# A change to a kernel

A Trainium2 kernel in raw Bass. Each change is traced through the code before it is run; then its result is given, and at the end why.

## The inputs

From the reference program:

~~~python
D_MODEL = 1024
BATCH = 1
SEQ = 1024
DEPTH = 1
DEC_BATCH = 8
DEC_SEQ = 1
PAST_LEN = 2048
PAGE_SIZE = 128
H_A = 4
HD_A = 64
G_B = 4
CHUNK_B = 128
W_B = 256
H_C = 4
HD_C = 64
DILATED_PAIRS = ((128, 1), (512, 4), (2048, 16))
WINDOW_C = 2048
N_BUCKETS = 32
MAX_DIST = 2048
POOL_WINDOWS = (2, 4, 8, 16)
G_D = 4
C_D = 64
POOL_BUF = 15
N_BRANCH = 4
MIX_W = 256
Q_BLOCK = 128
D_IN = 3 * H_A * HD_A + H_A + 2 * W_B + 3 * H_C * HD_C + G_D * C_D
N_EXPERTS = 16
N_GROUPS = 4
TOP_K = 2
D_EXPERT = 256
ALPHA = (2 * DEPTH) ** 0.25
BETA = (8 * DEPTH) ** -0.25
LN_EPS = 1e-5
NEG_INF = -1e30
kernel_name = 'hybrid_fox_gmlp_dilated_pool_moe_step'
~~~

The reference program's inputs, by name, type and shape:

~~~text
x_prompt: float32 [1, 1024, 1024]
x_sample: float32 [8, 1, 1024]
cache_k_a: float32 [1, 160, 128, 4, 64]
cache_v_a: float32 [1, 160, 128, 4, 64]
cache_logf_a: float32 [1, 160, 128, 4]
state_k_c: float32 [1, 8, 2048, 4, 64]
state_v_c: float32 [1, 8, 2048, 4, 64]
state_pool_d: float32 [1, 8, 15, 256]
page_table: int32 [8, 16]
w_in: float32 [1, 1024, 2308]
b_forget: float32 [1, 4]
sgu_ln_g: float32 [1, 256]
sgu_ln_b: float32 [1, 256]
w_spatial: float32 [1, 4, 128, 128]
b_spatial: float32 [1, 4, 128]
t5_table: float32 [32, 4]
w_pool: float32 [1, 4, 64, 64]
pool_scale: float32 [1, 256]
w_gate: float32 [1, 1024, 4096]
b_gate: float32 [1, 4, 1024]
w_branch: float32 [1, 4, 256, 1024]
w_out: float32 [1, 1024, 1024]
ln1_g: float32 [1, 1024]
ln1_b: float32 [1, 1024]
w_router: float32 [1024, 16]
b_router: float32 [16]
w1: float32 [1, 16, 1024, 256]
w3: float32 [1, 16, 1024, 256]
w2: float32 [1, 16, 256, 1024]
ln2_g: float32 [1, 1024]
ln2_b: float32 [1, 1024]
~~~

## The kernel

This version passes the check below. Parts that the changes do not touch are left out, as marked.

~~~python
import math
from contextlib import ExitStack
import numpy as np
import concourse.bass as bass
from concourse import mybir
F32 = mybir.dt.float32
F32R = mybir.dt.float32r
I32 = mybir.dt.int32
U32 = mybir.dt.uint32
ALU = mybir.AluOpType
ACT = mybir.ActivationFunctionType
AX = mybir.AxisListType
P = 128
D = 1024
KD = D // P
SEQ = 1024
NT = SEQ // P
NB = 8
TOK = SEQ + NB
# ... lines 20 to 22 left out
H = 4
HD = 64
W = 256
NE = 16
# ... lines 27 to 30 left out
NEG = -1e30
SCALE = HD ** -0.5
# ... lines 33 to 35 left out
OVER = (2 * TOK - 2) // P
SLOTS = (NE + OVER) * P
TBW = SEQ + P
WM = D + W
# ... lines 40 to 45 left out
SC = {"qka": 0, "vfa": 512, "qkc": 772, "vpd": 1284}
SW = 1796
def rows(t):
    return P if t < NT else NB
def build(nc, a):
    ctx = ExitStack()
    with ctx:
        names = [0]
        BASE = 16512
        def at(off, shape, dt=F32):
            names[0] += 1
            return ctx.enter_context(placed(nc, f"b{names[0]}_{off}", shape, dt, BASE + off))
        sems = {}
        GOES_ON = {
# ... lines 60 to 67 stand in the diff
            if name not in sems:
                sems[name] = ctx.enter_context(nc.semaphore(name))
            return sems[name]
        def N(name, count):
            return GOES_ON[name][1] + count
        TOKB = KD * TOK * 4
        XT, OT, MT, RING = 0, TOKB, 2 * TOKB, 3 * TOKB
        RINGB = TOKB + 8192
        QK = RING + RINGB
# ... lines 77 to 79 left out
        TMP = BI + 16384
        xT = at(XT, [P, KD, TOK])
        oT = at(OT, [P, 4, 2, TOK])
# ... lines 83 to 98 left out
        s_nat = at(TMP, [P, SW])
        o = TMP + SW * 4
        ident = at(o, [P, P]); o += 512
# ... lines 102 to 108 left out
        faz = at(o, [P, NT + 1, H]); o += 144
# ... lines 110 to 112 left out
        lpre = at(o, [P, NT, H]); o += 128
# ... lines 114 to 125 left out
        kv = at(o, [P, 2, 9, W]); o += 18432
        vo = at(o, [P, NB, W])
        lfg = at(o, [P, NB, 16, H]); o += 2048
        lfs = at(o, [P, 2, NB, 16, H]); o += 4096
# ... lines 130 to 136 stand in the diff
        bC = at(o, [P, 4, H]); o += 64
        bNew = at(o, [P, 1]); o += 32
# ... lines 139 to 141 left out
        dsum = at(o, [P, 32]); o += 128
        drec = at(o, [P, 32]); o += 128
# ... lines 144 to 156 stand in the diff
        sd = at(PSB + 7168, [P, W])
        spool = at(RING + 16384, [P, 16, W])
        ps = ctx.enter_context(nc.psum_tensor("ps", [P, 8, 512], F32))
        def pj_index(chunk, t):
            return PROJECTED.index((chunk, t))
        VFA_DONE = pj_index("vfa", NT - 1) + 1
# ... lines 163 to 165 left out
        OUT_DONE = []
        used = [0, 0]
        for br in range(2):
            for qt, _h in items:
                PT_USES[br].append(tuple(used))
# ... lines 171 to 174 left out
            OUT_DONE.append(used[0])
        OUT_USES = [[PT_USES[br][4 * (qt + 1) + 1][0] + 1 for qt in range(NT - 1)] + [OUT_DONE[br] - 1] for br in range(2)]
        PTC = (OUT_DONE[0], len(items) // 2)
        VD_A = [16 * (b + 1) * (1 + half) for b in range(NB) for half in range(2)]
        def values_c(b):
# ... lines 180 to 186 stand in the diff
        xH, xL = at(RING, [P, KD, TOK], F32R), at(XT, [P, KD, TOK], F32R)
        oH, oL = at(QK, [P, 4, 2, TOK], F32R), at(OT, [P, 4, 2, TOK], F32R)
        wg, wL = at(BI + 4608, [P, 2, WM + 1]), at(BI + 4608, [P, 2, WM + 1], F32R)
        wH = [at(RING + TOKB, [P, WM], F32R), at(PSB, [P, WM], F32R)]
# ... lines 191 to 195 left out
        DX = D + 4
        wo_raw = [at(OT, [P, KD, 512]), at(XT, [P, KD, 512])]
# ... lines 198 to 225 left out
        zeros = at(PSB + 4 * WM + 512, [P, DX // 2])
# ... lines 227 to 230 left out
        for nm, shape, dt in (("before", [P, P], F32), ("ones2", [P, P], F32), ("valid", [P, 9], F32), ("tileno", [P, OVER], F32),
                              ("brow", [P, 16], F32), ("first", [P, 16], F32), ("base", [P, 16], F32), ("token", [P, 9], F32)):
# ... lines 233 to 268 left out
        def emit_sp2(sp):
# ... lines 270 to 284 left out
            for nm in ("before", "valid", "tileno", "first", "base", "token"):
# ... lines 286 to 296 left out
            xs = a["xs"].rearrange("(t p) c -> t p c", p=P)
# ... lines 298 to 310 left out
            def load_w13(m, src):
                half = m % 2
# ... lines 313 to 350 left out
            sp.wait_ge(S("w13l"), N("w13l", 1))
# ... lines 352 to 355 left out
            sp.wait_ge(S("w13l"), N("w13l", 2))
            load_w13(5, a["w13"][2])
            for q in range(NQ):
                if q + 3 < NQ:
                    load_rows(q + 3)
                    src13, src2 = expert(q + 3)
                    for m in (2 * q + 6, 2 * q + 7):
                        sp.wait_ge(S("w13l"), N("w13l", m - 3))
                        load_w13(m, src13)
                if q + 3 < NQ:
                    sp.wait_ge(S("down"), N("down", q + 1))
                    load_w2(q + 3, src2)
            sp.wait_ge(S("w13l"), N("w13l", 2 * NQ))
            sp.wait_ge(S("hid"), N("hid", 2 * NQ))
            sp.dma_start(ln2[:, 0, :], a["ln2_g"].to_broadcast([P, D])).then_inc(S("ln2"), 16)
            sp.dma_start(ln2[:, 1, :], a["ln2_b"].to_broadcast([P, D])).then_inc(S("ln2"), 16)
            for u in range(2):
                sp.wait_ge(S(f"ys{u}"), 16 * (NQ // 2))
            for s in range(NT + 1):
                t = WORDER[s]
                r = rows(t)
                sp.dma_start(acc[0:r, s, 0:D], a["yd"][t * P:t * P + r, :]).then_inc(S(f"yg{s}"), 16)
            for s in range(NT + 1):
# ... lines 379 to 381 left out
                sp.dma_start(dst, acc[0:rows(t), s, 0:D]).then_inc(S("out"), 16)
# ... lines 383 to 385 left out
            for nm in ("out_pool", "out_vc", "out_va", "out_vb"):
                sp.wait_ge(S(nm), 16)
            sp.wait_ge(S("out_lf"), 32)
        def emit_pe2(pe, mm, tr):
            def mm3(out, hi, lo, mhi, mlo, start, stop):
# ... lines 391 to 398 stand in the diff
                        hi, lo = wH[u], wL[:, u, :]
                        for c in range(3):
                            s = ((u + c) % 2) * 2
                            tk = slice(c * CH, (c + 1) * CH)
                            pe.wait_ge(S("mp"), i * 6 + (24 * n + 3 * u + c + 1))
                            for k in range(KD):
# ... lines 405 to 410 stand in the diff
                            m.then_inc(S("mb"), 1)
            def y_half(s, n):
# ... lines 413 to 521 left out
        def emit_act2(act):
# ... lines 523 to 585 left out
            def rows_high(q):
# ... lines 587 to 589 left out
                for half in range(2):
                    act.wait_ge(S("xtr"), N("xtr", 2 * q + half + 1))
                    act.copy(xT_hi[u][:, 4 * half:4 * half + 4, :].rearrange("p k r -> p (k r)"), ps[:, 4 + half, :]
                             ).then_inc(S("xh"), 1)
            def silu(q):
                act.wait_ge(S("hid"), N("hid", 2 * (q + 1)))
                if q >= 2:
                    act.wait_ge(S("h"), N("h", q - 1))
                act.activation(hs[:, q % 2, :], ps[:, q % 2, 0:FE], ACT.Silu).then_inc(S("hs"), 1)
            def h_evict(q):
                act.wait_ge(S("htr"), N("htr", q + 1))
                if q >= 2:
                    act.wait_ge(S("down"), N("down", q - 1))
                act.copy(hT[:, q % 2].rearrange("p f r -> p (f r)"), ps[:, 6 + q % 2, 0:2 * P]).then_inc(S("hT"), 1)
            def out_low(q):
                u = q % 2
                act.wait_ge(S("dna"), N("dna", q + 1))
                act.wait_ge(S("xl"), N("xl", 2 * (q + 1)))
# ... lines 608 to 629 left out
            for s in range(NT + 1):
                r = rows(WORDER[s])
                z = acc[0:r, s, 0:D]
# ... lines 633 to 638 left out
                act.activation(f[:, 1:2], f[:, 0:1], ACT.Copy, scale=-1.0 / D).then_inc(S("sums"), 1)
                act.wait_ge(S("sums"), 3 * s + 2)
                act.activation(junk[0:r, :], z, ACT.Square, bias=f[:, 1:2], accum_out=f[:, 2:3]).then_inc(S("sums"), 1)
# ... lines 642 to 649 stand in the diff
                dve.tensor_copy(wH[g][:], wg[:, g, 0:WM]).then_inc(S("wsplit"), 1)
                dve.wait_ge(S("wsplit"), high_done)
                dve.tensor_tensor(wL[:, g, 0:WM], wg[:, g, 0:WM], wH[g][:].bitcast(F32), ALU.subtract
                                  ).then_inc(S("wsplit"), 1)
            def split_out_weights(k, done):
                raw, hi, lo = (w[:, bass.ds(k, 1), :].rearrange("p a n -> p (a n)") for w in (wo_raw[0], wo_hi[0], wo_lo[0]))
                dve.wait_ge(S("wo0"), 32)
                dve.tensor_copy(hi, raw).then_inc(S("wo0h"), 1)
                dve.wait_ge(S("wo0h"), done)
                dve.tensor_tensor(lo, raw, hi.bitcast(F32), ALU.subtract).then_inc(S("wo0s"), 1)
            def merge_weight(i, n, u, last):
                ch = i * 2 + u
                for c in range(3):
# ... lines 663 to 674 left out
                    if c == 1 and not last:
# ... lines 676 to 681 stand in the diff
                        merge_weight(i, n, u, False)
# ... lines 683 to 687 left out
            dve.sem_inc(S("merged"), 1)
            def merged_low(s):
# ... lines 690 to 693 left out
                dve.tensor_tensor(mL[:, :, t * P:t * P + r], m, mring[:, s % 3, :, 0:r].bitcast(F32), ALU.subtract).then_inc(S("mlo"), 1)
# ... lines 695 to 703 left out
            dve.sem_inc(S("zeroed"), 1)
# ... lines 705 to 710 left out
            def normed(s):
# ... lines 712 to 719 left out
                dve.sem_inc(S("z"), 1)
# ... lines 721 to 727 left out
                dve.wait_ge(S("sd"), s + 2)
# ... lines 729 to 824 left out
                link(dve.tensor_tensor(R["so"][:], inc, R["nt"][:], ALU.subtract))
                link(dve.tensor_scalar(R["so"][:], R["so"][:], float(P), float(NE * P - P), ALU.mult, ALU.add))
# ... lines 827 to 846 left out
            def w13_low(m):
                dve.wait_ge(S("w13h"), N("w13h", m + 1))
                raw, lo, hi = (w[:].rearrange("p k n -> p (k n)") for w in (w13_raw[m % 4], w13_lo[m % 3], w13_hi[m % 3]))
# ... lines 850 to 856 left out
                dve.tensor_scalar(rt["to"][:, q % 8:q % 8 + 1], xg[:, u, D + 3:D + 4], 0.0 if e < NE else rt["unused"][:, e - NE:e - NE + 1],
                                  4096.0, ALU.add, ALU.add)
# ... lines 859 to 939 left out
        def _(sp):
            sp.dma_start(ident[:], a["ident"]).then_inc(S("ident"), 16)
# ... lines 942 to 948 left out
            sp.dma_start(xT[:, :, SEQ:TOK], a["xT"][:, :, SEQ:TOK]).then_inc(S("xs"), 16)
# ... lines 950 to 954 left out
            sp.dma_start(t5[0:NBUCK, :], a["t5_table"]).then_inc(S("tbl"), 16)
            sp.dma_start(oh_rev[:], a["oh_rev"]).then_inc(S("tbl"), 16)
            sp.dma_start(oh_dec[:], a["oh_dec"]).then_inc(S("tbl"), 16)
            sp.dma_start(bfb[:], a["b_forget"].to_broadcast([P, H])).then_inc(S("cst"), 16)
            sp.dma_start(tri_neg[:], a["tri_neg"]).then_inc(S("cst"), 16)
            sp.dma_start(trisA[:], a["tri_after"]).then_inc(S("cst"), 16)
            sp.dma_start(causal[:], a["causal"]).then_inc(S("cst"), 16)
            sp.dma_start(gbB[:, 0, :], a["sgu_ln_g"].to_broadcast([P, W])).then_inc(S("cst"), 16)
            sp.dma_start(gbB[:, 1, :], a["sgu_ln_b"].to_broadcast([P, W])).then_inc(S("cst"), 16)
            sp.dma_start(wsp[:], a["w_spatial"]).then_inc(S("cst"), 16)
            sp.dma_start(trilB[:], a["tril_T"]).then_inc(S("cst"), 16)
            sp.dma_start(bsp[:], a["b_spatial"]).then_inc(S("cst"), 16)
            sp.dma_start(swb[0:NB, 0, :], a["w_spatial_00"].to_broadcast([NB, 4])).then_inc(S("cst"), 16)
            sp.dma_start(swb[0:NB, 1, :], a["b_spatial_0"].to_broadcast([NB, 4])).then_inc(S("cst"), 16)
            sp.dma_start(bNew[:], a["new_mask"]).then_inc(S("cst"), 16)
            sp.dma_start(ptk[:], a["row_group"]).then_inc(S("cst"), 16)
            sp.dma_start(psc[:], a["pool_scale"]).then_inc(S("cst"), 16)
            for b in range(NB):
                sp.dma_start(ptb[:, b:b + 1], a["page_rep"][b].rearrange("(p o) -> p o", o=1)).then_inc(S("cst"), 16)
            load_w(2)
            sp.wait_ge(S("tb_src"), 12)
            sp.dma_start(a["tb_dram"].rearrange("h (p u) -> p h u", p=P), tb_src[:]).then_inc(S("tb_out"), 16)
            def store_nat(chunk, kcol, out, src_out):
                for t in TILE_ORDER[1:]:
                    sp.wait_ge(S("evicted"), pj_index(chunk, t) + 1)
                    sp.dma_start(a[out][t * P:(t + 1) * P, :],
                                 nat[:, t % 2, kcol:kcol + W]).then_inc(S(f"st{t % 2}"), 16)
            def sample_out(chunk, pieces):
                c0, cw = SC[chunk], CHUNKS[chunk][1]
                sp.wait_ge(S("evicted"), pj_index(chunk, NT) + 1)
# ... lines 985 to 994 stand in the diff
            sp.wait_ge(S("lf"), 1)
# ... lines 996 to 1000 left out
            store_nat("qka", W, "k_a_p", None)
            load_w(4)
            sp.wait_ge(S("tb_out"), 16)
            sp.wait_ge(S("pt_free0"), OUT_DONE[0])
            sp.dma_start(bands[:], a["bands"]).then_inc(S("bands"), 16)
            sp.wait_ge(S("wpb0"), 1)
            for g in range(4):
                lo = 64 * (g % 2)
                sp.dma_start(wpb[lo:lo + 64, g // 2, lo:lo + 64], a["w_pool"][g]).then_inc(S("bands"), 16)
            sp.wait_ge(S("sc_free"), 32)
            for h in range(H):
# ... lines 1012 to 1017 stand in the diff
            sp.dma_start(spool[0:NB, 0:15, :], a["state_pool"]).then_inc(S("spool"), 16)
            sp.dma_start(spool[0:NB, 15, :], s_nat[0:NB, 1540:1796]).then_inc(S("spool"), 16)
            sp.wait_ge(S("evicted"), pj_index("vpd", NT - 1) + 1)
            sp.dma_start(a["v_c_p"].rearrange("(t p) w -> p t w", p=P), vp[:, :, 0:W]).then_inc(S("out_vc"), 16)
# ... lines 1022 to 1024 left out
        def _(pe):
# ... lines 1026 to 1028 left out
            def project(chunk, t):
# ... lines 1030 to 1033 left out
                if n == 0:
                    pe.wait_ge(S("xs") if t == NT else S(f"xq{t // 2}"), 16)
                if j >= 2:
                    pe.wait_ge(S("evicted"), j - 1)
# ... lines 1038 to 1044 left out
            pe.wait_ge(S("tbl"), 48)
            pe.wait_ge(S("cleared"), 1)
# ... lines 1047 to 1059 left out
            pe.wait_ge(S("wsp_m"), 4)
# ... lines 1061 to 1180 left out
            def values_a(s):
                b, half = s // 2, s % 2
# ... lines 1183 to 1186 left out
                nr = 8 + half
# ... lines 1188 to 1217 left out
            pe.wait_ge(S("pt_free0"), OUT_DONE[0])
            pe.wait_ge(S("sc_free"), 32)
# ... lines 1220 to 1229 left out
            pe.wait_ge(S("evicted"), 45)
# ... lines 1231 to 1258 left out
            def bias_c():
                pe.wait_ge(S("tb_in"), 64)
                pe.wait_ge(S("oDn"), 6)
                pe.wait_ge(S("so"), 1)
# ... lines 1263 to 1265 left out
                if n == HEADS_C:
                    heads_out(1, 6 + n % 2)
# ... lines 1268 to 1274 stand in the diff
            def evict(chunk, t):
                j = pj_index(chunk, t)
# ... lines 1277 to 1279 left out
                if chunk == "uv":
                    act.activation(uv[0:r, t, :], src, ACT.Gelu_apprx_tanh).then_inc(S("evicted"), 1)
                    return
                if t == NT:
                    cw = CHUNKS[chunk][1]
                    if chunk == "vfa":
                        act.wait_ge(S("cleared"), 2)
                        act.copy(fa[0:r, NT, :], src[:, W:W + H])
                    act.copy(s_nat[0:r, SC[chunk]:SC[chunk] + cw], src[:, 0:cw]).then_inc(S("evicted"), 1)
                    return
                i = TILE_ORDER.index(t)
                if chunk in ("qka", "qkc"):
                    if i >= 3:
                        act.wait_ge(S(f"qk_tr_{chunk}"), i - 2)
                        act.wait_ge(S(f"st{t % 2}"), 16 * (t // 2 + 4 * (chunk == "qkc")))
                    elif chunk == "qkc":
                        act.wait_ge(S("ot"), NT)
                    act.copy(nat[:, t % 2, :], src).then_inc(S("evicted"), 1)
                elif chunk == "vfa":
# ... lines 1299 to 1302 left out
                    act.copy(fa[:, t, :], src[:, W:W + H]).then_inc(S("evicted"), 1)
                else:
                    if i == 1:
                        act.wait_ge(S("pv"), 32)
                        act.wait_ge(S("out_va"), 16)
                    act.copy(vp[:, t, :], src).then_inc(S("evicted"), 1)
# ... lines 1309 to 1311 left out
            act.activation(rs[:], rs2[:], ACT.Sqrt).then_inc(S("sd"), 1)
# ... lines 1313 to 1322 left out
            act.wait_ge(S("faz"), 1)
            act.activation(fae[:], faz[:], ACT.Exp, scale=-1.0).then_inc(S("softplus"), 1)
            act.wait_ge(S("softplus"), 1)
            act.activation(fal[:], fae[:], ACT.Ln, bias=1.0).then_inc(S("softplus"), 1)
            for t in TILE_ORDER[1:]:
                evict("qka", t)
            def values_out(b):
                act.wait_ge(S("dv"), 2 * b + 2)
                act.copy(vo[0:H, b, :], ps[0:H, 2 + b % 2, 0:W]).then_inc(S("vo"), 1)
            def attention(br):
                def weights(n):
                    qt, h = items[n]
                    L = P * (qt + 1)
                    act.wait_ge(S("sc_free"), 32 * br + n + 1)
# ... lines 1337 to 1339 left out
                def blocks(n):
# ... lines 1341 to 1343 left out
                    if n >= 2:
                        act.wait_ge(S("pv"), 32 * br + n - 1)
                    act.copy(p_T[:, n % 2, 0:w], ps[:, 4, 0:w]).then_inc(S("pt_free0"), 1)
                def out_T(qt):
                    act.wait_ge(S("ot"), NT * br + qt + 1)
                    act.copy(oT[:, 2 * br, :, qt * P:(qt + 1) * P],
                             ps[:, 4, 0:2 * P].rearrange("p (f r) -> p f r", f=2)).then_inc(S("pt_free0"), 1)
# ... lines 1351 to 1359 left out
            def values_ready(i):
                for step in SLOTS_A[i]:
                    if step in range(1, 16, 2):
                        values_out(step // 2)
            attention(0)
            for i, t in enumerate(TILE_ORDER):
                if i == 2:
                    act.wait_ge(S("dsh"), 1)
                    act.activation(sA[:], sA[:], ACT.Exp).then_inc(S("dex"), 1)
# ... lines 1369 to 1375 stand in the diff
                values_ready(9 + i)
            for n in range(6):
                f, c = n // 3, n % 3
                act.wait_ge(S("po_mm"), n + 1)
                act.activation(oT[:, 3, f, c * CH:(c + 1) * CH], ps[:, n % 2, 0:CH], ACT.Copy,
                               scale=psc[:, f:f + 1]).then_inc(S("oDn"), 1)
            act.wait_ge(S("oDn"), 6)
            act.sem_inc(S("oD"), 1)
# ... lines 1384 to 1386 left out
        def _(dve):
            n_chain = [0]
            def link(ins):
                n_chain[0] += 1
                ins.then_inc(S("dve_chain"), 1)
                dve.wait_ge(S("dve_chain"), n_chain[0])
            link(dve.memset(t5[NBUCK:NBUCK + 1, :], 1.0))
            dve.sem_inc(S("cleared"), 1)
            link(dve.memset(fa[:], 0.0))
            dve.sem_inc(S("cleared"), 1)
# ... lines 1397 to 1400 left out
            dve.sem_inc(S("cleared"), 1)
            dve.wait_ge(S("cst"), 16 * 22)
# ... lines 1403 to 1405 left out
            dve.sem_inc(S("idx"), 1)
            for g in range(4):
                dve.tensor_tensor(wsp[:, g, :], wsp[:, g, :], trilB[:], ALU.mult).then_inc(S("wsp_m"), 1)
            for i, t in enumerate(TILE_ORDER):
                r = rows(t)
                dve.wait_ge(S("evicted"), i + 1)
# ... lines 1412 to 1416 left out
            dve.wait_ge(S("sd"), 1)
# ... lines 1418 to 1424 left out
            dve.sem_inc(S("v_done"), 1)
# ... lines 1426 to 1434 left out
            def to_oT(n_branch, sem_in, sem_out):
                for t in range(NT + 1):
                    r = rows(t)
                    dve.wait_ge(S(sem_in), t + 1)
                    dst = oT[:, n_branch, :, t * P:t * P + r] if n_branch is not None else dT[:, :, t * P:t * P + r]
                    dve.tensor_copy(dst, ps[:, 4 + t % 2, 0:2 * P].rearrange("p (f r) -> p f r", f=2)[:, :, 0:r]
                                    ).then_inc(S(sem_out), 1)
# ... lines 1442 to 1448 stand in the diff
            cur = 0
            for d in (1, 2, 4, 8):
# ... lines 1451 to 1454 left out
            assert cur == 0
            dve.tensor_tensor(ltot[:].rearrange("p (b h) -> p b h", b=NB), lfs[:, 0, :, 0, :], lfg[:, :, 0, :],
# ... lines 1457 to 1474 stand in the diff
                    t = TILE_ORDER[i]
                    dve.wait_ge(S(f"qk_tr_{chunk}"), i)
                    if i == 1 and chunk == "qka":
                        dve.wait_ge(S("out_vb"), 16)
                        link(dve.memset(qT[64:P], 0.0))
                    src = ps[:, 4 + t % 2, :].rearrange("p (f r) -> p f r", f=4)
                    for h in range(2):
                        dve.tensor_scalar(q_of(br, h)[64 * h:64 * h + 64, :, t * P:(t + 1) * P], src[64 * h:64 * h + 64, 0:2, :],
                                          SCALE, None, ALU.mult)
                    link(dve.tensor_copy(kT[:, :, t * P:(t + 1) * P], src[:, 2:4, :]))
                    dve.sem_inc(S(f"qkT_{chunk}"), 1)
            dve.wait_ge(S("evicted"), VFA_DONE)
            fz = fa[:].rearrange("p t h -> p t h")
            link(dve.tensor_tensor(fz, fz, bfb[:].rearrange("p (o h) -> p o h", o=1).to_broadcast([P, NT + 1, H]), ALU.add))
            link(dve.tensor_scalar(faz[:], fa[:], -1.0, None, ALU.mult))
            dve.tensor_tensor(faz[:], faz[:], fa[:], ALU.max).then_inc(S("faz"), 1)
            dve.wait_ge(S("softplus"), 2)
            link(dve.scalar_tensor_tensor(lf[:], fa[:], 0.0, fal[:], ALU.min, ALU.subtract))
            dve.sem_inc(S("lf"), 1)
            link(dve.memset(lpre[:, 0, :], 0.0))
# ... lines 1495 to 1507 stand in the diff
                dve.wait_ge(S("heads"), N("heads", br + 1))
                for f in range(2):
                    for hh in range(2):
                        src = ps[64 * hh:64 * hh + 64, bank, 384 + 16 * f:400 + 16 * f].rearrange("p (b h) -> p b h", h=2)[:, :, hh]
                        m = dve.tensor_copy(oT[64 * hh:64 * hh + 64, 2 * br, f, SEQ:TOK], src)
                link(m)
                dve.sem_inc(S("so"), 1)
            def attention(br, bias_of, side):
                def shifted(n):
# ... lines 1517 to 1520 left out
                    dve.tensor_tensor_reduce(out=p_sb[:, n % 2, 0:L], in0=src, in1=bias_of(h, qt), scale=-1.0,
                                             scalar=3.0e38, op0=ALU.add, op1=ALU.min,
                                             accum_out=am[:, n % 4:n % 4 + 1]).then_inc(S("sc_free"), 1)
                def blocks(n):
                    qt, h = items[n]
                    if qt >= 4:
                        dve.wait_ge(S("pt1"), PT_USES[br][n][1] + 1)
                        if n >= 2:
                            dve.wait_ge(S("pv"), 32 * br + n - 1)
                        w = P * (qt + 1) - 512
                        dve.tensor_copy(p_T[:, n % 2, 512:512 + w], ps[:, 5, 0:w]).then_inc(S("pt_free1"), 1)
                def norm(n):
# ... lines 1533 to 1535 left out
                    dve.wait_ge(S("pv"), 32 * br + n + 1)
# ... lines 1537 to 1541 left out
                    if br and n in VALUES_C:
                        dve.tensor_copy(vo[0:H, VALUES_C[n], :], ps[0:H, 6 + n % 2, P:P + W]).then_inc(S("vo"), 1)
# ... lines 1544 to 1548 left out
                shifted(1)
                for n in range(32):
# ... lines 1551 to 1564 stand in the diff
            dve.wait_ge(S("lsuf"), 1)
            link(dve.tensor_tensor(ltot[:], ps[:, 6, 0:32], lgb[:], ALU.add))
            dve.sem_inc(S("ba"), 1)
# ... lines 1568 to 1576 stand in the diff
                mxv = mx[:, 0:32].rearrange("p (b h) -> p b h", b=NB)
                dve.tensor_reduce(mxv, v, AX.X, ALU.max).then_inc(S("dmx"), 1)
                dve.wait_ge(S("dmx_tr"), br + 1)
                dve.tensor_reduce(mcol[0:32, :], ps[0:32, 6, 0:P], AX.X, ALU.max).then_inc(S("dmc"), 1)
# ... lines 1581 to 1583 left out
                dve.tensor_tensor(s[:], s[:], mb, ALU.subtract).then_inc(S("dsh"), 1)
                dve.wait_ge(S("dex"), br + 1)
                dve.tensor_reduce(dsum[:].rearrange("p (b h) -> p b h", b=NB), v, AX.X, ALU.add).then_inc(S("dsum"), 1)
# ... lines 1587 to 1589 left out
                between()
                rb = drec[:].rearrange("p (b o h) -> p b o h", b=NB, o=1).to_broadcast([P, NB, n, H])
# ... lines 1592 to 1602 stand in the diff
            dve.wait_ge(S("spool"), 32)
            for g, w in enumerate(WINDOWS):
                v = spool[0:NB, 16 - w:16, 64 * g:64 * g + 64].rearrange("p w c -> p c w")
                link(dve.tensor_reduce(sd[0:NB, 64 * g:64 * g + 64], v, AX.X, ALU.add))
                link(dve.scalar_tensor_tensor(sd[0:NB, 64 * g:64 * g + 64], sd[0:NB, 64 * g:64 * g + 64], 1.0 / w,
                                              spool[0:NB, 15, 64 * g:64 * g + 64], ALU.mult, ALU.subtract))
# ... lines 1609 to 1613 left out
            dve.sem_inc(S("dn"), 1)
            to_oT(None, "d_tr", "dT")
            decode_out(0, 6)
# ... lines 1617 to 1631 stand in the diff
            def gather(dst, src, index, sem):
                return pool.indirect_dma_start(dst, None, src, bass.IndirectOffsetOnAxis(index, 0)).then_inc(S(sem), 16)
# ... lines 1634 to 1653 stand in the diff
                    pool.dma_start(v[:, n, :], a["state_v"][b, PAST - w:PAST:d, :]).then_inc(S(f"vc{b % 4}"), 16)
                pool.dma_start(v[0:1, 3, :], a["s_dram"][b:b + 1, 1284:1284 + W]).then_inc(S(f"vc{b % 4}"), 16)
            def load_q(n, b, lo):
                if n >= 2:
# ... lines 1658 to 1712 stand in the diff
        def __enter__(self):
# ... lines 1714 to 1757 left out
OUTS = {"y_p": (SEQ, D), "y_s": (NB, D), "k_a_p": (SEQ, W), "v_a_p": (SEQ, W), "lf_p": (SEQ, H), "k_a_s": (NB, W),
        "v_a_s": (NB, W), "lf_s": (NB, H), "k_c_p": (SEQ, W), "v_c_p": (SEQ, W), "k_c_s": (NB, W), "v_c_s": (NB, W),
        "pool_p": (15, W), "pd_s": (NB, W), "vb_s": (NB, W)}
SHAPES = {"y_p": (1, SEQ, D), "y_s": (NB, 1, D), "k_a_p": (1, 1, NT, P, H, HD), "v_a_p": (1, 1, NT, P, H, HD),
# ... lines 1762 to 1768 stand in the diff
    x = np.concatenate([v["x_prompt"].reshape(SEQ, D), v["x_sample"].reshape(NB, D)])
# ... lines 1770 to 1774 left out
    arrays = {
        "x": x, "xT": split_k(np.ascontiguousarray(x.T)), "w_in": split_k(v["w_in"][0]),
        "w_merge": np.concatenate([wg, wb, bg], -1).reshape(4 * KD, P, WM + 1), "w_out": split_k(v["w_out"][0]), "w_router": split_k(v["w_router"]),
        "w13": w13.reshape(NE, P, -1), "w2": v["w2"][0].reshape(NE, 2, P, D).transpose(0, 2, 1, 3).reshape(NE, P, -1),
# ... lines 1779 to 1803 left out
~~~

## The check

Each version is built for the chip and then run in the instruction-level simulator with its race detector on. The run must end, and the outputs must be finite and agree with the reference within bounds. A version can fail by a data race, a semaphore race, a deadlock, NaN or inf, wrong values, a read of memory that it has not written, or a refusal by the build. The simulator fills memory that was never written with NaN and refuses most reads of bytes that still belong to an earlier tile.

## Change 1, to the kernel above

~~~diff
--- before.py
+++ after.py
@@ -60,8 +60,9 @@
             "hid": ("sc", 64), "h": ("sc_free", 64), "hs": ("ex", 64), "htr": ("pv", 64), "hT": ("evicted", 45),
             "xtr": ("proj", 45), "xh": ("pt0", 64), "xl": ("ks", 24), "w13h": ("kq", 24), "w13l": ("dv", 24),
             "dna": ("tb_mm", 13), "down": ("tb_src", 13), "ya": ("obT", 9), "yb": ("dT", 9),
-            "kc0": ("kdma0", 128), "kc1": ("kdma1", 256), "vc0": ("vdma0", 128), "vc1": ("lfg", 128), "vc2": ("vdma1", 256),
-            "vc3": ("qd0", 128), "vo": ("lpre", 1), "heads": ("ltot", 1),
+            "kc0": ("kdma0", 128), "kc1": ("kdma1", 128), "self": ("wsp_m", 4), "selfs": ("tbl", 48), "selfd0": ("ident", 16), "selfd1": ("cst", 352),
+            "vc0": ("vdma0", 128), "vc1": ("lfg", 128), "vc2": ("vdma1", 256),
+            "vc3": ("qd0", 128), "os": ("softplus", 2), "oh": ("faz", 1), "vo": ("lpre", 1), "heads": ("ltot", 1),
         }
         def S(name):
             name = GOES_ON.get(name, (name, 0))[0]
@@ -130,7 +131,7 @@
         qb = at(o, [P, 2, W]); o += 2048
         sA = at(o, [P, NB, 17, H]); o += 2176
         sC = at(o, [P, NB, 4, H]); o += 512
-        kc = at(RING + TOKB, [P, 2, 4, W])
+        kc = at(RING + TOKB, [P, 2, 3, W])
         idx = at(o, [P, NB, 4], U32); o += 128
         ptb = at(o, [P, NB], I32); o += 32
         ptk = at(o, [P, 4]); o += 16
@@ -144,13 +145,15 @@
         ltot = at(o, [P, 32]); o += 128
         trisA = at(o, [P, P]); o += 512
         ones = at(o, [P, P]); o += 512
+        tri_neg = at(o, [P, P]); o += 512
+        ones_neg = at(o, [P, P]); o += 512
+        selfs = at(o, [P, 2, H]); o += 32
         assert o <= RING, (o, RING)
+        kq = [at(OT + (2 + u) * (TOKB // 4), [P, 8, W]) for u in range(2)]
         oh_rev = at(OT, [NBUCK + 1, TBW])
         tb_src = at(OT + 4608, [P, 4, TBW])
         oh_dec = at(OT + 23040, [NBUCK + 1, 4, P])
         t5 = at(OT + 25088, [NBUCK + 1, H])
-        tri_neg = at(OT + 25600, [P, P])
-        ones_neg = at(OT + 26112, [P, P])
         bands = at(PSB, [P, 4, 3, P])
         wpb = at(PSB + 6144, [P, 2, P])
         dT = at(RING, [P, 2, TOK])
@@ -180,7 +183,7 @@
             return kv[:, b // 2 % 2, 4 * (b % 2):4 * (b % 2) + 4, :]
         SLOTS_A = {i: ["top", "spread", "total"][i:i + 1] if i < 3 else [i - 3] for i in range(18)}
         for i, step in enumerate(("top_c", "spread_c", "total_c")):
-            SLOTS_A[12 + i].append(step)
+            SLOTS_A[13 + i].append(step)
         SLOTS_A[17].append(15)
         VALUES_C = {3 + 2 * b: b for b in range(NB)}
         HEADS_C = 22
@@ -391,8 +394,9 @@
                 mm(out, hi, mhi, start=start, stop=False)
                 mm(out, hi, mlo, start=False, stop=False)
                 return mm(out, lo, mhi, start=False, stop=stop)
-            pe.wait_ge(S("so"), 3)
             for n in range(4):
+                if n:
+                    pe.wait_ge(S("os"), N("os", n))
                 with pe.Fori(0, KD // 2) as i:
                     for u in range(2):
                         pe.wait_ge(S("wsplit"), i * 4 + (16 * n + 2 * u + 2))
@@ -405,6 +409,8 @@
                                 w = slice(k * P, (k + 1) * P)
                                 m = mm3(ps[:, s, 0:CH], hi[:, w], lo[:, w], xH[:, k, tk], xL[:, k, tk], k == 0, k == KD - 1)
                             m.then_inc(S("mg"), 1)
+                            if n == 0:
+                                pe.wait_ge(S("so"), 3)
                             for f in range(2):
                                 w = slice(D + f * P, D + (f + 1) * P)
                                 m = mm3(ps[:, s + 1, 0:CH], hi[:, w], lo[:, w], oH[:, n, f, tk], oL[:, n, f, tk], f == 0, f == 1)
@@ -642,8 +648,6 @@
                 act.wait_ge(S("sums"), 3 * s + 3)
                 act.activation(f[:, 3:4], f[:, 2:3], ACT.Sqrt, scale=1.0 / D, bias=epsb[0:r, :]).then_inc(S("sd"), 1)
         def emit_dve2(dve, link):
-            link(dve.memset(zeros[:], 0.0))
-            dve.sem_inc(S("zeroed"), 1)
             dve.sem_inc(S("mp"), 2)
             def split_weights(g, wait, high_done):
                 dve.wait_ge(S(f"wg{g}"), wait)
@@ -676,6 +680,12 @@
                         split_weights(1 - u, i * 16 + 16 * (4 * n + u + 1), i * 4 + (16 * n + 2 * u + 3))
                 dve.sem_inc(S("merge_free"), 1)
             split_weights(0, 16, 1)
+            dve.wait_ge(S("out_vc"), 16)
+            link(dve.tensor_copy(oH[:, 0], oT[:, 0]))
+            link(dve.tensor_tensor(oL[:, 0], oT[:, 0], oH[:, 0].bitcast(F32), ALU.subtract))
+            dve.sem_inc(S("so"), 1)
+            link(dve.memset(zeros[:], 0.0))
+            dve.sem_inc(S("zeroed"), 1)
             for n in range(4):
                 with dve.Fori(0, KD // 2 - (n == 3)) as i:
                     for u in range(2):
@@ -985,10 +995,17 @@
                 sp.dma_start(a["s_dram"][:, c0:c0 + cw], s_nat[0:NB, c0:c0 + cw]).then_inc(S(f"sd_{chunk}"), 16)
                 for out, lo in pieces:
                     sp.dma_start(a[out], s_nat[0:NB, lo:lo + W]).then_inc(S("out"), 16)
+            def self_scores(br, to):
+                sp.wait_ge(S("self"), N("self", br + 1))
+                there = a["self_dram"][br:br + 1, :]
+                sp.dma_start(there.rearrange("o (b h) -> (o b) h", h=H), selfs[0:NB, br, :]).then_inc(S("selfs"), 16)
+                sp.wait_ge(S("selfs"), N("selfs", 16 * (br + 1)))
+                sp.dma_start(to, there.rearrange("o (b h) -> o b h", h=H)).then_inc(S(f"selfd{br}"), 16)
             sp.wait_ge(S("v_done"), 1)
             sp.dma_start(a["vb_s"], uv[0:NB, NT, W:2 * W]).then_inc(S("out_vb"), 16)
             sample_out("vfa", [("v_a_s", 512)])
             sample_out("qka", [("k_a_s", 256)])
+            self_scores(0, sA[0:1, :, 16, :])
             load_w(3)
             sp.wait_ge(S("evicted"), pj_index("vfa", NT - 1) + 1)
             sp.dma_start(a["v_a_p"].rearrange("(t p) w -> p t w", p=P), va[:]).then_inc(S("out_va"), 16)
@@ -1012,6 +1029,7 @@
                 src = a["tb_dram"][h, P - 1:P - 1 + P * (TBW - 1)].rearrange("(p u) -> p u", u=TBW - 1)[:, 0:SEQ]
                 sp.dma_start(tb[:, h, :], src).then_inc(S("tb_in"), 16)
             sample_out("qkc", [("k_c_s", 1028)])
+            self_scores(1, sC[0:1, :, 3, :])
             store_nat("qkc", W, "k_c_p", None)
             sample_out("vpd", [("v_c_s", 1284), ("pd_s", 1540)])
             sp.wait_ge(S("proj"), 36)
@@ -1268,7 +1286,6 @@
             attention(1, bias_c, lambda k, h: vp[:, k, h * 64:h * 64 + 64], side_c)
             pe.wait_ge(S("on"), 64)
             pe.wait_ge(S("pt_free0"), OUT_DONE[1])
-            pe.sem_inc(S("merge_free"), 2)
             emit_pe2(pe, mm, tr)
         @block.scalar
         def _(act):
@@ -1369,7 +1386,7 @@
                 evict("qkc", t)
                 values_ready(i)
             for i, t in enumerate(TILE_ORDER):
-                if i == 5:
+                if i == 6:
                     act.wait_ge(S("dsh"), 2)
                     act.activation(sC[:], sC[:], ACT.Exp).then_inc(S("dex"), 1)
                 evict("vpd", t)
@@ -1442,7 +1459,13 @@
             dve.wait_ge(S("tb_out"), 16)
             to_oT(1, "ob_tr", "obT")
             link(dve.memset(oT[0:64, 0, :, 0:SEQ], 0.0))
-            link(dve.memset(oT[0:64, 2, :, 0:SEQ], 0.0))
+            link(dve.memset(sA[:, :, 16, :], NEG))
+            def self_score(br, lo):
+                link(dve.tensor_tensor(sd[0:NB, :], s_nat[0:NB, lo:lo + W], s_nat[0:NB, lo + W:lo + 2 * W], ALU.mult))
+                link(dve.tensor_reduce(selfs[0:NB, br, :], sd[0:NB, :].rearrange("p (h d) -> p h d", h=H), AX.X, ALU.add))
+                dve.sem_inc(S("self"), 1)
+            dve.wait_ge(S("evicted"), pj_index("qka", NT) + 1)
+            self_score(0, 0)
             dve.wait_ge(S("lfg"), 16 * NB)
             link(dve.memset(lfs[:, :, :, 15, :], 0.0))
             link(dve.tensor_copy(lfs[:, 0, :, 0:15, :], lfg[:, :, 1:16, :]))
@@ -1457,18 +1480,15 @@
                               ALU.add).then_inc(S("ltot"), 1)
             def key_sums(s):
                 b, half = s // 2, s % 2
-                nr = 8 + half
                 dve.wait_ge(S("kq"), s + 1)
-                dve.tensor_reduce(sA[:, b, half * 8:half * 8 + nr, :],
-                                  kv[:, half, 0:nr, :].rearrange("p r (h d) -> p r h d", h=H),
+                dve.tensor_reduce(sA[:, b, half * 8:half * 8 + 8, :], kq[half][:].rearrange("p r (h d) -> p r h d", h=H),
                                   AX.X, ALU.add).then_inc(S("ks"), 1)
             def key_sums_c(b):
                 dve.wait_ge(S("kq"), 16 + b + 1)
-                dve.tensor_reduce(sC[:, b, :, :], kc[:, b % 2].rearrange("p r (h d) -> p r h d", h=H),
+                dve.tensor_reduce(sC[:, b, 0:3, :], kc[:, b % 2].rearrange("p r (h d) -> p r h d", h=H),
                                   AX.X, ALU.add).then_inc(S("ks"), 1)
-            key_sums(0)
-            key_sums(1)
-            key_sums(2)
+            for i in range(5):
+                key_sums(i)
             def qk_evict(chunk, first=1, last=8):
                 br = ("qka", "qkc").index(chunk)
                 for i in range(first, last + 1):
@@ -1495,13 +1515,12 @@
             for t in range(1, NT):
                 link(dve.tensor_tensor(lpre[:, t, :], lpre[:, t - 1, :], lf[:, t - 1, :], ALU.add))
             dve.sem_inc(S("lpre"), 1)
-            key_sums(3)
+            key_sums(5)
+            key_sums(6)
             for i in range(1, 9):
                 qk_evict("qka", i, i)
-                key_sums(3 + i)
+                key_sums(6 + i)
             for n in range(8):
-                if n in (2, 6):
-                    key_sums(12 + n // 4)
                 dve.wait_ge(S("fb_mm"), n + 1)
                 dve.tensor_copy(fb[:, n // 2, (n % 2) * 512:(n % 2) * 512 + 512], ps[:, 6 + n % 2, :]).then_inc(S("fb"), 1)
             def decode_out(br, bank):
@@ -1551,14 +1570,19 @@
                     blocks(n)
                     if n + 2 < 32:
                         shifted(n + 2)
+                        if br and n + 2 == 31:
+                            dve.wait_ge(S("sc_free"), 64)
+                            dve.sem_inc(S("merge_free"), 2)
                     norm(n)
                     side(n)
             def side_a(n):
-                if n in (1, 3):
-                    key_sums(14 + n // 2)
+                if n == 1:
+                    key_sums(15)
             attention(0, lambda h, qt: fb[:, h, 0:P * (qt + 1)], side_a)
-            link(dve.memset(kc[:, :, 3, :], 0.0))
-            dve.sem_inc(S("cleared"), 1)
+            link(dve.memset(oT[0:64, 2, :, 0:SEQ], 0.0))
+            link(dve.memset(sC[:, :, 3, :], 0.0))
+            dve.wait_ge(S("evicted"), pj_index("qkc", NT) + 1)
+            self_score(1, SC["qkc"])
             link(dve.memset(wpb[:], 0.0))
             dve.sem_inc(S("wpb0"), 1)
             dve.wait_ge(S("lgb"), 16)
@@ -1568,9 +1592,10 @@
             link(dve.tensor_tensor(lfs[:, 0], lfs[:, 0],
                                    ltot[:].rearrange("p (b o h) -> p b o h", b=NB, o=1).to_broadcast([P, NB, 16, H]), ALU.add))
             dve.wait_ge(S("ks"), 16)
+            dve.wait_ge(S("selfd0"), N("selfd0", 16))
             s16 = sA[:, :, 0:16, :]
             link(dve.scalar_tensor_tensor(s16, s16, SCALE, lfs[:, 0], ALU.mult, ALU.add))
-            link(dve.tensor_scalar(sA[:, :, 16, :], sA[:, :, 16, :], SCALE, bNew[:, 0:1], ALU.mult, ALU.add))
+            link(dve.tensor_scalar(sA[:, :, 16, :], sA[:, :, 16, :], SCALE, None, ALU.mult))
             def decode_softmax(br, s, before_total, between):
                 n = s.shape[2]
                 v = s[:].rearrange("p b r h -> p b h r")
@@ -1592,11 +1617,14 @@
                 dve.tensor_tensor(s[:], s[:], rb, ALU.mult).then_inc(S("dp"), 1)
             decode_softmax(0, sA, lambda: qk_evict("qkc", 1, 1), lambda: None)
             qk_evict("qkc", 2, 2)
-            for i in range(3, 7):
-                key_sums_c(2 * i - 6)
-                key_sums_c(2 * i - 5)
+            key_sums_c(0)
+            key_sums_c(1)
+            qk_evict("qkc", 3, 3)
+            for i in range(4, 9):
                 qk_evict("qkc", i, i)
-            qk_evict("qkc", 7, 8)
+                key_sums_c(i - 2)
+            key_sums_c(7)
+            dve.wait_ge(S("selfd1"), N("selfd1", 16))
             link(dve.tensor_scalar(sC[:], sC[:], SCALE, None, ALU.mult))
             link(dve.tensor_tensor(sC[:], sC[:], bC[:].rearrange("p (o r) h -> p o r h", o=1).to_broadcast([P, NB, 4, H]), ALU.add))
             decode_softmax(1, sC, lambda: None, lambda: None)
@@ -1617,15 +1645,8 @@
             def split_x(k):
                 link(dve.tensor_copy(xH[:, k, :], xT[:, k, :]))
                 dve.tensor_tensor(xL[:, k, :], xT[:, k, :], xH[:, k, :].bitcast(F32), ALU.subtract)
-            def split_o(lo, hi):
-                link(dve.tensor_copy(oH[:, :, :, lo:hi], oT[:, :, :, lo:hi]))
-                link(dve.tensor_tensor(oL[:, :, :, lo:hi], oT[:, :, :, lo:hi], oH[:, :, :, lo:hi].bitcast(F32), ALU.subtract))
             attention(1, lambda h, qt: tb[:, h, SEQ - P - P * qt:SEQ],
                       lambda n: split_x(n // 3) if n < 24 and n % 3 == 1 else None)
-            dve.wait_ge(S("pt_free0"), OUT_DONE[1])
-            dve.wait_ge(S("out_vc"), 16)
-            split_o(0, TOK)
-            dve.sem_inc(S("so"), 1)
             emit_dve2(dve, link)
         @block.gpsimd
         def _(pool):
@@ -1634,20 +1655,17 @@
             pool.wait_ge(S("idx"), 1)
             for b in range(NB):
                 gather(lfg[:, b].rearrange("p r h -> p (r h)"), a["cache_lf"], idx[:, b, 2:3], "lfg")
-            def load_a(s, which):
+            def load_keys(s):
                 b, half = s // 2, s % 2
-                gather(kv[:, half, 0:8, :].rearrange("p r w -> p (r w)"), a[f"cache_{which}"],
-                       idx[:, b, half:half + 1], f"{which}dma{half}")
+                gather(kv[:, half, 0:8, :].rearrange("p r w -> p (r w)"), a["cache_k"], idx[:, b, half:half + 1], f"kdma{half}")
+            def load_values(s):
+                b, half = s // 2, s % 2
+                gather(kv[:, half, 0:8, :].rearrange("p r w -> p (r w)"), a["cache_v"], idx[:, b, half:half + 1], f"vdma{half}")
                 if half:
-                    if which == "k" and b == 0:
-                        pool.wait_ge(S("sd_qka"), 16)
-                    lo = 256 if which == "k" else 512
-                    pool.dma_start(kv[0:1, 1, 8, :], a["s_dram"][b:b + 1, lo:lo + W]).then_inc(S(f"{which}dma1"), 16)
+                    pool.dma_start(kv[0:1, 1, 8, :], a["s_dram"][b:b + 1, 512:512 + W]).then_inc(S("vdma1"), 16)
             def keys_c(b):
                 for n, (w, d) in enumerate(DILATED):
                     pool.dma_start(kc[:, b % 2, n, :], a["state_k"][b, PAST - w:PAST:d, :]).then_inc(S(f"kc{b % 2}"), 16)
-            def new_key_c(b):
-                pool.dma_start(kc[0:1, b % 2, 3, :], a["s_dram"][b:b + 1, 1028:1028 + W]).then_inc(S(f"kc{b % 2}"), 16)
             def load_values_c(b):
                 v = values_c(b)
                 for n, (w, d) in enumerate(DILATED):
@@ -1658,55 +1676,63 @@
                     pool.wait_ge(S("kq"), 2 * (n - 1) if n <= NB + 1 else 16 + n - 1 - NB)
                 pool.dma_start(qb[:, n % 2, :], a["s_dram"][b:b + 1, lo:lo + W].to_broadcast([P, W])
                                ).then_inc(S(f"qd{n % 2}"), 16)
-            def times_q(k, r, n):
+            def times_q(out, k, r, n):
                 q = qb[:, n % 2, :].rearrange("p (o w) -> p o w", o=1).to_broadcast([P, r, W])
-                pool.tensor_tensor(k, k, q, ALU.mult).then_inc(S("kq"), 1)
-            pool.wait_ge(S("cleared"), 3)
-            load_a(0, "k")
-            load_a(1, "k")
+                pool.tensor_tensor(out, k, q, ALU.mult).then_inc(S("kq"), 1)
+            load_keys(0)
+            load_keys(1)
+            pool.wait_ge(S("sd_qka"), 16)
             load_q(0, 0, 0)
+            pool.wait_ge(S("tb_out"), 16)
             for s in range(16):
                 b, half = s // 2, s % 2
                 if half == 0 and b + 1 < NB:
                     load_q(b + 1, b + 1, 0)
                 pool.wait_ge(S(f"qd{b % 2}"), 16 * (b // 2 + 1))
-                pool.wait_ge(S(f"kdma{half}"), 16 * (b + 1) * (1 + half))
-                times_q(kv[:, half, 0:8 + half, :], 8 + half, b)
+                pool.wait_ge(S(f"kdma{half}"), 16 * (b + 1))
+                if s >= 2:
+                    pool.wait_ge(S("ks"), s - 1)
+                times_q(kq[half][:], kv[:, half, 0:8, :], 8, b)
                 if s + 2 < 16:
-                    pool.wait_ge(S("ks"), s + 1)
-                    load_a(s + 2, "k")
+                    pool.wait_ge(S("kq"), s + 1)
+                    load_keys(s + 2)
             pool.wait_ge(S("sd_vfa"), 16)
-            for s in range(2):
-                pool.wait_ge(S("ks"), 15 + s)
-                load_a(s, "v")
-            def next_values(s):
+            pool.wait_ge(S("cleared"), 3)
+            pool.wait_ge(S("kq"), 16)
+            load_values(0)
+            load_values(1)
+            def key_step_c(b):
+                if b + 1 < NB:
+                    load_q(NB + b + 1, b + 1, SC["qkc"])
+                pool.wait_ge(S(f"qd{b % 2}"), 64 + 16 * (b // 2 + 1))
+                pool.wait_ge(S(f"kc{b % 2}"), N(f"kc{b % 2}", 48 * (b // 2 + 1)))
+                times_q(kc[:, b % 2], kc[:, b % 2], 3, NB + b)
+            pool.wait_ge(S("pv"), 32)
+            keys_c(0)
+            keys_c(1)
+            pool.wait_ge(S("sd_qkc"), 16)
+            load_q(NB, 0, SC["qkc"])
+            key_step_c(0)
+            key_step_c(1)
+            for s in range(2, 16):
                 pool.wait_ge(S("dv"), s - 1)
-                load_a(s, "v")
-            pool.wait_ge(S("cleared"), 4)
-            for b in range(2):
-                keys_c(b)
-            pool.wait_ge(S("sd_qkc"), 16)
-            load_q(NB, 0, 772)
-            for b in range(2):
-                new_key_c(b)
-            for b in range(NB):
-                if b + 1 < NB:
-                    load_q(NB + b + 1, b + 1, 772)
-                pool.wait_ge(S(f"qd{b % 2}"), 64 + 16 * (b // 2 + 1))
-                pool.wait_ge(S(f"kc{b % 2}"), N(f"kc{b % 2}", 64 * (b // 2 + 1)))
-                times_q(kc[:, b % 2], 4, NB + b)
-                if b + 2 < NB:
-                    pool.wait_ge(S("ks"), 16 + b + 1)
-                    keys_c(b + 2)
-                    new_key_c(b + 2)
-                if b in (4, 6):
-                    next_values(b // 2)
-            for s in range(4, 16):
-                next_values(s)
+                load_values(s)
+                if s < NB:
+                    pool.wait_ge(S("ks"), 16 + s - 1)
+                    keys_c(s)
+                    key_step_c(s)
             pool.wait_ge(S("sd_vpd"), 16)
             for b in range(NB):
                 pool.wait_ge(S("dv"), 15 + b // 2 if b < 4 else 16 + b - 3)
                 load_values_c(b)
+            pool.wait_ge(S("so"), 2)
+            pool.wait_ge(S("pv"), 64)
+            pool.wait_ge(S("pt_free0"), OUT_DONE[1])
+            pool.wait_ge(S("out_vc"), 16)
+            for n in range(1, 4):
+                pool.tensor_copy(oH[:, n], oT[:, n]).then_inc(S("oh"), 1)
+                pool.wait_ge(S("oh"), N("oh", n))
+                pool.tensor_tensor(oL[:, n], oT[:, n], oH[:, n].bitcast(F32), ALU.subtract).then_inc(S("os"), 1)
             emit_pool2(pool)
 def placed(nc, name, shape, dt, offset):
     class _C:
@@ -1762,7 +1788,7 @@
           "lf_p": (1, 1, NT, P, H), "k_a_s": (1, NB, 1, H, HD), "v_a_s": (1, NB, 1, H, HD), "lf_s": (1, NB, 1, H),
           "k_c_p": (1, 1, SEQ, H, HD), "v_c_p": (1, 1, SEQ, H, HD), "k_c_s": (1, NB, 1, H, HD),
           "v_c_s": (1, NB, 1, H, HD), "pool_p": (1, 1, 15, W), "pd_s": (1, NB, 1, W), "vb_s": (1, NB, 1, W)}
-SCRATCH = {"s_dram": ((NB, SW), F32), "tb_dram": ((H, P * TBW), F32), "xs": ((SLOTS, D + 4), F32),
+SCRATCH = {"s_dram": ((NB, SW), F32), "self_dram": ((2, NB * H), F32), "tb_dram": ((H, P * TBW), F32), "xs": ((SLOTS, D + 4), F32),
            "yd": ((TOK, D), F32)}
 def lay_out(v):
     v = {k: np.asarray(x) for k, x in v.items()}
~~~

### Trace

1. Hunks in order.
- GOES_ON: `kc1` base 256→128; new aliases `self`, `selfs`, `selfd0`, `selfd1`, `os`, `oh`.
- `kc` shrinks to 3 rows; `kq` (two buffers over oT branches 2, 3) is new; `tri_neg`, `ones_neg` move; `selfs` is new; +1056 bytes of `o`.
- `SLOTS_A`: C softmax steps move to slots 13 to 15; Act's C exponential moves to i == 6.
- PE merge: `so` wait moves inside, `os` waits added; PE's `merge_free` +2 goes to DVE.
- `emit_dve2`: `zeros` memset moves later; branch 0 split enters.
- SP `self_scores`, DVE `self_score`, memsets of sA row 16 (NEG) and sC row 3 (0.0).
- `key_sums` reordered; the memset of oT branch 2 moves after `attention(0)`.
- Pool: keys, values and C keys reordered; branches 1 to 3 of oH/oL split there. `self_dram` scratch.

2. Alias counts. kdma1 now receives 8 gathers (b = 0..7), 128, equal to the new `kc1` base; kdma0 also 128. vdma1 keeps a gather and a row per b: 16·2·8 = 256. `cst` has 14 single loads and 8 page loads: 22·16 = 352, matching `selfd1`. `wsp_m` ends at 4, `tbl` at 48, `ident` at 16, `softplus` at 2, `faz` at 1. Could a late increment satisfy an early wait? `self` follows DVE's `to_oT(1, "ob_tr", "obT")`, which waits for PE transposes that follow PE's early waits; `os` and `oh` come after pv 64. Consistent.

3. `kq` extent. TOKB = 8·1032·4 = 33024, a quarter is 8256. kq[0] is OT+16512..24704, kq[1] OT+24768..32960; each 8·256·4 = 8192. Old tenants are tb_src (4608..23040), oh_dec (23040..25088), t5 (25088..25104), and tri_neg/ones_neg, now moved. Pool waits `tb_out` 16, so tb_src has been read. oh_dec and t5 are PE operands, which tb_out alone does not cover. Pool's product also waits qd0, hence `sd_qka`, hence the evicted qka sample projection. PE starts the table work with `pe.wait_ge(S("tbl"), 48)` near the head; the exact place of its last table matmul is left out. If it precedes that projection, in-order matmul completion covers it. No printed line contradicts this.

4. A keys by count. s = 0, 1 write kq[0], kq[1]. s = 2 waits ks 1, the reduction of s = 0; s = 15 waits ks 14, that of s = 13. `load_keys(s + 2)` waits kq s+1, so the product has read kv first. Gather waits are 16·(b+1), one gather per half. DVE reduces 0..4, then 5, 6, then 7..14 through `key_sums(6 + i)`, then 15 in `side_a(1)`: sixteen, matching `ks` 16. Is any skipped or out of order? No.

5. Do oT branches 2 and 3 collide with kq? The branch 2 memset now follows `attention(0)`, after key 15. The qkc evictions follow that memset. Act writes branch 3 only after `po_mm`, which depends on later work. Branch 0 (0..8256) and branch 1 (..16512) are disjoint from kq. No live overlap.

6. Self scores. s_nat columns 0/256 and 772/1028 are q/k of A and C under `lo`, `lo + W`; each read follows the sample eviction. selfs[0:8, br] is written, then `self` rises, SP stores 32 floats to `self_dram`, waits `selfs` for the full 16, and reads back to sA[0:1, :, 16, :], shape [1, 8, 4]. The Trainium skill's DMA page requires that semaphore wait between a DMA write and a DMA reading it; it is present. The NEG memset is linked before `self` rises, so DMA writes partition 0 after it. Partitions 1 and up become NEG·SCALE = −1.25e29, finite, whose exponential is 0. For C the added mask stays finite. DVE waits `selfd0` 32 and `selfd1` 368 before reading. `sd` lies at PSB+7168, just past wpb (6144+1024), so the bands loads miss it; whether something else occupied it early is left out.

7. Can SP blocking in `self_scores` deadlock? Call 0 blocks before `load_w(3)`; DVE reaches `self_score(0)` after `to_oT(1)`, needing uv work and the sample projection of earlier chunks. Call 1 needs `self_score(1)`, which waits the qkc sample eviction, first in Act's qkc loop and before SP's nat stores matter. DVE raises `wpb0` after it, while SP waits `wpb0` earlier than `sample_out("qkc")`; the score reads s_nat directly, not a DMA, so no cycle.

8. C keys. kc is now 2·3·256·4 = 6144 bytes, and DMA fills it after pv 32. The old guard was DVE's end of `attention(0)`, itself past pv 32. The tenant of that place is left out; p_T is 8192 bytes wide at most and is read by PE, which pv would free. Row 3 is absent from kc, and sC row 3 has its own writer. kc waits are 48·(b//2+1), three loads each. load_q: n = 8 waits 14, n = 9 waits 16, n = 10 waits 17, n = 15 waits 22; each is the last use of its qb half.

9. Pool's interleaving against DVE and PE. Products C0 and C1 need no dv. At s = 2 Pool waits dv 1, which slot 3 gives (step 0), then ks 17, then C2. DVE does C0, C1 before evict 3 and asks for C2 after evict 4, when PE can already pass slot 3. At s = 5: dv 4 (slot 6), ks 20, that is C3, done after evict 5. Key 7: dv 6 (slot 8), ks 22, that is C5 after evict 7; DVE asks for C7 after evict 8. Softmax C starts at slot 13. Its spread at slot 14 precedes Act's exponential at i == 6, before Act's slot 15, where total_c stands. No circular wait.

10. vo shares its offset with lfg, lfs and qb (2048+4096+2048 = 8192), so vo[6], vo[7] lie on qb. Could Act write them while Pool reads q? dv 14 comes at slot 16, after PE's top_c at 13, which needs DVE past kq 24. Closed. Values row 8 keeps zeros off partition 0: Pool waits `cleared` 3, and keys write rows 0:8 only.

11. `merge_free`. DVE signals after sc_free 64, once shifted(31), the last printed reader of tb at BI, is complete. wg at BI+4608 may then load. Whether the hidden loader also fills another place on this signal is left out; that is the riskiest unseen part.

12. Output split. DVE converts oT branch 0 after norm(31) has waited pv 64 and after out_vc; oH[:, 0] is QK..+8256. Branch 0 was finished in the A phase. Pool waits so 2 (the second decode_out), pv 64, pt_free0 OUT_DONE[1] (last out_T, later on Act than oDn), and out_vc. It then writes oH[:, 1..3], waits its own `oh`, and subtracts in place. All operands are SBUF, legal for GpSimd. PE waits so 3 before branch 0 and `os` 2+n before branch n. The earlier xH/xL reads now rest on `wsplit`, incremented later on DVE's strict FIFO than split_x. `pe.wait_ge(S("on"), 64)` still guards PSUM.

13. Space. From kv the printed items total 18432+8192+2176+512+128+32+16+64+32+256+128+1024+1056 = 32048. The start and several items are left out, so the total against RING cannot be formed.

14. Nothing printed fails. The riskiest new access is kq over oh_dec and oT, closed by `sd_qka`, `tb_out` and the late memset; the earlier `merge_free` and the hidden space remain doubts. The forecast is a pass.

Verdict before the run: it passes the check (chance of passing: 69 in 100).

### Result

The version failed with a data race.

~~~text
RaceCondition: Single-core race (core 0)
READ(b46_94848_94) without proper synchronization with prior op WRITE(b46_94848_94) which is DVE instruction #346, but this READ is only synchronized with DVE instructions through #345.
Prior Instruction I-9355 : DVE TensorReduce wait:S[kq]>=23 out=[dt.float32@b46_94848_94_set+96:[[128, 128], [1, 12]]] in=[dt.float32@b47_132096_95_set:[[1536, 128], [64, 12], [1, 64]]] op=AluOpType.add axis=AxisListType.X  update:S[ks]++1
Current Instruction I-9359 : DVE TensorScalarPtr wait:S[cst]>=368 out=[dt.float32@b46_94848_94_set:[[128, 128], [1, 128]]] in=[dt.float32@b46_94848_94_set:[[128, 128], [1, 128]], 0.125] op0=AluOpType.mult reverse0=False op1=AluOpType.bypass reverse1=False apply_transpose=False is_tensor_scalar_addr=False is_scalar_tensor_tensor=False is_tensor_tensor_scan=False negate_second_output=False  update:S[dve_chain]++1
~~~

## Trying a fix

The message's prior write is `key_sums_c(6)`: its wait is `kq` 16+6+1 = 23, and its output starts at element 6·16 = 96 of `sC`. The current instruction, scaling all of `sC`, waits only `cst` 368, the alias of `selfd1` 16. That count covers the self-score DMA, not DVE's own reductions. Formerly `qk_evict("qkc", 7, 8)` followed `key_sums_c(7)`, and its linked copies ordered every reduction before the scaling. The new loop's `key_sums_c(i - 2)` puts reduction 6 after eviction 8, and 7 follows, so no link covers either. DVE queue order does not make such a read safe. A repair must wait for both reductions: `ks` 16+8 = 24, just before the scaling. Branch A already waits `ks` 16.

~~~diff
--- before.py
+++ after.py
@@ -1625,4 +1625,5 @@
                 key_sums_c(i - 2)
             key_sums_c(7)
+            dve.wait_ge(S("ks"), 24)
             dve.wait_ge(S("selfd1"), N("selfd1", 16))
             link(dve.tensor_scalar(sC[:], sC[:], SCALE, None, ALU.mult))
~~~

Sixteen A reductions and eight C reductions raise `ks` to exactly 24, so the new wait can end and covers the writes of reductions 6 and 7 before `sC` is scaled. The alias `xl` starts at 24, and its work comes after this point. No memory or further count changes. What remains is a fault hidden behind the first: the output split, the earlier `merge_free` and left-out lines have not yet been shown clean, but the printed waits cover them. Chance of passing: 80 in 100.

The patched version passed the check.

The run confirms that the order was missing and that waiting for `ks` 24 supplies it; the patched version was not run on a chip. The patch cures the fault and gives up no part of the change: it adds one wait and moves no instruction. "its work comes after this point" is a guess, because the lines that raise `xl` are left out; "the printed waits cover them" likewise cannot be said of left-out lines.

## Why change 1 failed

The deciding rule, from the Trainium skill's VectorE page, is that queue order alone does not make a VectorE read of an earlier VectorE write safe.

That page measures stale same-engine reads without a semaphore, and says one intervening DVE op removes them. The pair that the message names has `key_sums_c(7)` between. Back-to-back `key_sums_c(7)` and the scaling stay exposed, but whether columns 112 to 123 come back stale is not run, so harm on a chip is unclear.

The trace in hindsight. Step 6 fell short: "DVE waits `selfd0` 32 and `selfd1` 368 before reading" is true, but for sC the step checked only the writers of row 3, the memset and the DMA. It took no account of the reductions that write rows 0 to 2. Step 9 followed the reordered calls up to "DVE asks for C7 after evict 8", but asked only whether Pool, PE and DVE could progress, never what orders C6 and C7 before the scaling.

The printed code shows the gap: `key_sums_c` ends in `.then_inc(S("ks"), 1)` without `link`. Branch A has `dve.wait_ge(S("ks"), 16)` in the matching place, the count that step 4 names; branch C had no counterpart until the patched version. Step 14's "Nothing printed fails" is therefore false. Step 12's "Branch 0 was finished in the A phase" is false for the decode columns: `decode_out(0, 6)` writes `SEQ:TOK` of branch 0 after the C softmax, and DVE's `link` there orders it before the split, so it did no harm.

To carry over. When a reordering moves VectorE writes past the last chained instruction before their reader, check that the reader still waits on a semaphore raised by those writes or by a later VectorE compute instruction (not by a bare `sem_inc`), directly or through an engine that waited for one of these, or that an explicit drain stands between. A wait for a DMA into the same tile does not cover them unless that DMA was itself ordered after them.
